# A change to a kernel

A Trainium2 kernel in raw Bass. Each change is traced through the code before it is run; then its result is given, and at the end why.

## The inputs

From the reference program:

~~~python
D_MODEL = 2048
BATCH = 1
SEQ = 256
DEPTH = 1
CHUNK = 64
CONV_WIDTH = D_MODEL
CONV_K = 3
SSM_WIDTH = D_MODEL // 2
SSM_GROUP = 16
SSM_GROUPS = SSM_WIDTH // SSM_GROUP
SSM_STATE = 64
DT_MIN = 0.001
DT_MAX = 0.1
RMS_EPS = 1e-6
_SIZES = (CONV_WIDTH, CONV_WIDTH, CONV_WIDTH, CONV_WIDTH,
          SSM_WIDTH, SSM_WIDTH,
          D_MODEL, D_MODEL)
N_IN = int(sum(_SIZES))
SPLITS = tuple(int(s) for s in np.cumsum(_SIZES)[:-1])
HEAD_DIM = 64
ATTN_WIDTH = D_MODEL // 2
RWKV_WIDTH = D_MODEL - ATTN_WIDTH
N_ATTN_HEADS = ATTN_WIDTH // HEAD_DIM
N_RWKV_HEADS = RWKV_WIDTH // HEAD_DIM
DILATED_PATTERNS = ((128, 1), (512, 4), (2048, 16))
REL_BUCKETS = 32
REL_MAX_DIST = 2048
RWKV_DECAY_RANK = max(32, int(round(1.8 * RWKV_WIDTH ** 0.5 / 32)) * 32)
RWKV_A_RANK = max(32, int(round(1.8 * RWKV_WIDTH ** 0.5 / 32)) * 32)
RWKV_GATE_RANK = max(32, int(round(0.6 * RWKV_WIDTH ** 0.8 / 32)) * 32)
IN_COLS = 3 * ATTN_WIDTH + RWKV_COLS
GN_EPS = 64e-5
def setup_inputs(seed=0):
    out = dict(first_inputs(seed))
    for name, value in second_inputs(seed + 1).items():
        if name != "x":
            out[name + "_2"] = value
    return out
def setup_inputs(seed=0):
    import zlib
    import numpy as np
    out = dict(_drawn_inputs(seed))
    spreads = {}
    factors = {'norm_g': 4.303,
     'a_re': 64.0,
     'a_im': 64.0,
     'log_dt': 64.0,
     'b_re': 64.0,
     'b_im': 64.0,
     'c_re': 64.0,
     'c_im': 64.0,
     'b_glu': 64.0,
     'rwkv_w_up_2': 2.884,
     'rwkv_a0_2': 3.196,
     'rwkv_k_k_2': 28.604,
     'rwkv_ln_w_2': 2.88,
     'rwkv_ln_b_2': 7.432}
    for name, (base, spread) in spreads.items():
        noise = np.random.default_rng([zlib.crc32(name.encode()), seed]).standard_normal(out[name].shape)
        drawn = base * np.exp(spread * noise) if base else spread * noise
        out[name] = __import__('jax').numpy.asarray(drawn.astype(out[name].dtype))
    for name, factor in factors.items():
        out[name] = (out[name] * factor).astype(out[name].dtype)
    return out
~~~

## The kernel

This version passes the check below. Parts that the changes do not touch are left out, as marked.

~~~python
import math
from contextlib import ExitStack
import numpy as np
import concourse.bass as bass
# ... lines 5 to 10 stand in the diff
P = 128
L = 256
D = 2048
KB = D // P
SSM = 1024
SB = SSM // P
STATE_TILES = 64 * 64 // P
TPB = STATE_TILES // SB
EPS = 1e-6
FFN = 5632
FB = FFN // P
HEADS = 16
PAIRS = HEADS // 2
CH = 64
NCH = L // CH
INV = 16
DECAY_SCALE = math.exp(-0.5)
GN_EPS = 64e-5
ATTN_SCALE = 64 ** -0.5
ROUND = 1.5 * 2.0 ** 23
TWO_PI = 2 * math.pi
SIN_SCALE = 6.283185
PI_A = 6.28125
PI_B = 0.0019350051879882812
PI_C = TWO_PI - PI_A - PI_B
U = 1024
RING = 4
STREAM = [("u", 8, 16), ("zb", 8, 16), ("conv", 64, 160), ("gb", 16, 32), ("outa", 16, 32), ("glu", 8, 8),
          ("outb", 16, 16), ("wo", 16, 32), ("lora", 3, 6), ("rkv", 24, 48), ("qkv", 0, 48),
          ("wouta", 0, 16), ("woutb", 16, 16), ("ffn", 88, 176), ("down", 16, 96)]
UNIT0, BLOCK0 = {}, {}
_u = _b = 0
for _n, _blk, _units in STREAM:
    UNIT0[_n], BLOCK0[_n] = _u, _b
    _u += _units
    _b += _blk
UNITS_MAIN = UNIT0["down"]
UNITS = _u
PCOLS = {}
_c = 0
for _n, _w in [("norm_g", 16), ("conv0", 16), ("conv1", 16), ("conv2", 16), ("final_g", 16),
               ("norm1", 16), ("norm2", 16), ("final2", 16), ("b_glu", 8), ("d_skip", 8),
               ("mix_rkv", 24), ("mix_lo", 3), ("w0", 8), ("a0", 8), ("k_k", 8), ("k_a", 8),
               ("r_k", 8), ("ln_w", 8), ("ln_b", 8), ("a_re", 32), ("a_im", 32), ("log_dt", 32)]:
    PCOLS[_n] = (_c, _w)
    _c += _w
NPAR = _c
# ... lines 58 to 64 stand in the diff
NCONST = _c
class At:
    def __init__(self, c, m=0, i=None):
        self.c, self.m, self.i = c, m, i
    def __add__(self, k):
        return At(self.c + k, self.m, self.i)
    def v(self, k=0):
        return self.c + k if self.i is None else self.i * self.m + (self.c + k)
    def turns(self, ring, k=0):
        assert self.m % ring == 0
        n = self.c // ring + k
        return n if self.i is None else self.i * (self.m // ring) + n
class Links:
    def __init__(self, eng, sem):
        self.eng, self.sem, self.base, self.k, self.per, self.i = eng, sem, 0, 0, 0, None
    def __call__(self, ins):
        self.k += 1
        ins.then_inc(self.sem, 1)
        self.wait()
    def wait(self):
        n = self.base + self.k
        self.eng.wait_ge(self.sem, n if self.i is None else self.i * self.per + n)
    def loop(self, i, per, start=0):
        self.turned = self.base + self.k
        self.base, self.k, self.i, self.per = self.turned - per * start, 0, i, per
    def done(self, turns):
        assert self.k == self.per, f"the loop's body has {self.k} links"
        self.base, self.k, self.i = self.turned + self.per * turns, 0, None
def hybrid_kernel(nc, wmain, wdown, bst_dram, cst_dram, par_dram, const_dram, x_dram, lora_dram,
                  gup_dram, bias_dram, out_dram):
    ctx = ExitStack()
    with ctx:
        base = -(-nc.sbuf_base // 64) * 64
        ctx.enter_context(nc.sbuf_tensor("arena", [P, nc.sbuf_usable_end // 4 - base // 4 - 32], F32))
        K = 1024
        def at(name, offset, shape, dtype=F32):
            return nc.alloc_sbuf_tensor_at(name, [P, *shape], dtype, offset=base + offset)
        def sem(name):
            return ctx.enter_context(nc.semaphore(name))
        raw = at("w_raw", 0, [RING, U])
        whi = at("w_hi", 16 * K, [RING, U], F32R)
        wlo = at("w_lo", 32 * K, [RING, U], F32R)
# ... lines 107 to 112 stand in the diff
        acc = at("acc", small + 2 * K, [2, L])
        tz = at("tz", small + 4 * K, [2, L])
        gt = at("gt", small + 6 * K, [2, L])
        f = at("f_val", small + 8 * K, [2, L])
        tmp = at("tmp", small + 10 * K, [2, L])
        sq = at("sq", small + 12 * K, [2, L])
        gg = at("gg", small + 14 * K, [KB])
        phi = at("phi", small + 14 * K + 64, [STATE_TILES])
        rho = at("rho", small + 14 * K + 192, [STATE_TILES])
        work = small + 14 * K + 320
        def wk(name, kb, shape, dtype=F32):
            assert base + work + kb * K + 4 * int(np.prod(shape)) <= nc.sbuf_usable_end, name
            return at(name, work + int(kb * K), shape, dtype)
        def hilo(name, kb, blocks):
            t = wk(name, kb, [2, blocks, L], F32R)
            return t, t[:, 0, :, :], t[:, 1, :, :]
        xs, xh, xl = hilo("xs", 0, KB)
        yas, yah, yal = hilo("yas", 32, KB)
        ug = at("u_then_gelu", 48 * K, [SB, L])
        szb = at("silu_zb", 56 * K, [SB, L])
        sga = wk("gate_a", 64, [KB, L])
        sqx = wk("sqx", 64, [KB, L])
        sgb = wk("sig_gb", 80, [KB, L])
        vbuf = tz[:, 0, :]
        convv = sq[:, 0, :]
        convc = wk("conv_cgv", 119, [L + 2])
        ones0, eps0 = gt[:, 0, 0:P], gt[:, 1, 0:1]
        cosi = wk("cos_t", 80, [TPB, L])
        sini = wk("sin_t", 84, [TPB, L])
        turn = wk("turns", 88, [TPB, L])
        frac = wk("turn_frac", 92, [TPB, L])
        bstage, ustage = wk("b_stage", 96, [2, P]), wk("u_stage", 97, [L])
        m1, m2, whole_turns = wk("m1", 100, [2, L]), wk("m2", 102, [2, L]), wk("whole_turns", 100, [TPB, L])
        gs = [wk("g_scan", 104, [2, L]), acc]
        o1, o2 = turn[:, 0:2, :], turn[:, 2:4, :]
        hs = wk("h_state", 106, [2, 2, L])
        cstage = wk("c_stage", 110, [TPB, 2, 32])
        cp = wk("c_prime", 111, [SB, TPB, 2, 32])
        craw = wk("c_raw", 32, [2, STATE_TILES, 32])
        cw = wk("c_work", 40, [2, STATE_TILES, 32])
        sv = {n: wk("s_" + n, 48 + i / 8, [STATE_TILES]) for i, n in enumerate(
            ["dt", "theta", "kk", "t0", "t1", "t2", "abs", "sin", "cos", "er", "den", "lr", "li",
             "kre", "kim", "nkim"])}
        ybs, ybh, ybl = hilo("ybs", 0, SB)
        yos, yoh, yol = hilo("yos", 48, SB)
        ms, mh, ml = hilo("ms", 0, KB)
        ns, nh, nl = hilo("ns", 32, KB)
        lora = wk("lora_up", 88, [1024])
        zs = wk("z_shift", 92, [L + 2])
        lo = wk("lora_lo", 94, [L])
        sgl = sq
        zr = wk("rkv", 64, [24, L])
        qkv = wk("qkv", 88, [6, L])
        aa = wk("a_gate", 0, [8, L])
        sw = wk("sig_w", 8, [8, L])
        abr = wk("ar_hat", 16, [2, 8, L])
        ba, br = abr[:, 0, :, :], abr[:, 1, :, :]
        bb = wk("b_hat", 112, [8, L])
        rs, en = wk("kk_root", 96, [8, L]), wk("e_neg", 104, [8, L])
        kr, rr, vr = zr[:, 0:8, :], zr[:, 8:16, :], zr[:, 16:24, :]
        pc = at("chunk_decay", small + 8 * K + 256, [8, NCH])
        gup = wk("g_up", 112, [2, 1024])
        bkc = wk("bk_chunk", 32, [8, 2, CH])
        ga, *grs = (wk(n, o, [2, 8, CH]) for n, o in (("g_a", 88), ("g_r_even", 36), ("g_r_odd", 92)))
        st = wk("stack", 48, [8, 2, CH])
        bkt = wk("bk_tokens", 52, [8, P])
        mat = {n: wk("m_" + n, o, [8, CH]) for n, o in [
            ("n", 96), ("f", 98), ("nt", 40), ("w", 42), ("n2", 44), ("n2t", 46), ("n4", 56),
            ("n4t", 58), ("md", 60)]}
        xv = at("x_chunk", small + 6 * K, [8, CH])
        state = wk("state", 62, [8, CH])
        gnt = wk("gn_tmp", 32, [8, L])
        gsb = wk("out_gate", 48, [8, L])
        vt = wk("v_tok", 100, [2, P])
        pt = wk("p_t", 97, [2, 384])
        biasb = at("bias", small + 2 * K, [2, 2, 384])
        eb = wk("e_val", 94, [2, 384])
        mxs = at("row_max", small + 8 * K, [2, 2, 2, 4])
        x3s, x3h, x3l = hilo("x3s", 0, KB)
        atth, attl = wk("att_h", 0, [8, L], F32R), wk("att_l", 101, [8, L], F32R)
        rwh, rwl = wk("rwkv_h", 40, [8, L], F32R), wk("rwkv_l", 56, [8, L], F32R)
        acts, ah, al = hilo("act", 32, FB)
        main = ctx.enter_context(nc.psum_tensor("ps_main", [P, 4, 512], F32))
        aux = ctx.enter_context(nc.psum_tensor("ps_aux", [P, 4, 512], F32))
        def par_c(name, j):
            c, w = PCOLS[name]
            if isinstance(j, int):
                return par[:, c + j:c + j + 1]
            return par[:, bass.ds(j + c, 1)]
        def cst(name):
            c, w = CCOLS[name]
            return const[:, c:c + w]
        w_loaded = [sem(f"w_loaded{s}") for s in range(RING)]
        hi_ready, lo_ready, unit_used = sem("hi_ready"), sem("lo_ready"), sem("unit_used")
        bank_free = [sem(f"bank_free{b}") for b in range(4)]
        x_loaded = [sem(f"x_loaded{c}") for c in range(4)]
        par_loaded, const_loaded, c_loaded = sem("par_loaded"), sem("const_loaded"), sem("c_loaded")
        dve_link, act_link, pool_link = sem("dve_link"), sem("act_link"), sem("pool_link")
        xsq_ready, acc_ready, ssq_ready, root_ready = sem("xsq_ready"), sem("acc_ready"), sem("ssq_ready"), sem("root_ready")
        xg_ready, xn_ready, xhi_ready, xs_ready = sem("xg_ready"), sem("xn_ready"), sem("xhi_ready"), sem("xs_ready")
        u_staged, ones_ready, c_prime, ga_copied, ga_sig = sem("u_staged"), sem("ones_ready"), sem("c_prime"), sem("ga_copied"), sem("ga_sig")
        ybh_ready, f_ready, mh_ready, x_again = sem("ybh_ready"), sem("f_ready"), sem("mh_ready"), sem("x_again")
        in_ready = sem("in_ready")
        rstd_ready, rstd2_ready = sem("rstd_ready"), sem("rstd2_ready")
        gate_out = sem("gate_out")
        s_act, s_dve = sem("scan_par_act"), sem("scan_par_dve")
        scan_const = sem("scan_const")
        b_loaded, c_staged, turns_ready, frac_ready, trig_ready = (
            sem("b_loaded"), sem("c_staged"), sem("turns_ready"), sem("frac_ready"), sem("trig_ready"))
        bu_ready, bu_used, h_ready, h_used, y_used = sem("bu_ready"), sem("bu_used"), sem("h_ready"), sem("h_used"), sem("y_used")
        gs_ready = sem("gs_ready")
        ya_ready, gelu_ready, yb_ready, glu_out, yo_ready, m_ready = (
            sem("ya_ready"), sem("gelu_ready"), sem("yb_ready"), sem("glu_out"), sem("yo_ready"), sem("m_ready"))
        res_ready, sq_ready = sem("res_ready"), sem("sq_ready")
        out_stored = sem("out_stored")
        norm_sum, norm_root, ms_ready = sem("norm_sum"), sem("norm_root"), sem("ms_ready")
        lora_loaded, gup_loaded = sem("lora_loaded"), sem("gup_loaded")
        lo_shifted, lo_act, up_mm, up_act = sem("lo_shifted"), sem("lo_act"), sem("up_mm"), sem("up_act")
        affine_par, act_log, rkv_out, kk_ready, kk_clamped, kk_root, kk_unit = (
            sem(n) for n in ("affine_par", "act_log", "rkv_out", "kk_ready", "kk_clamped", "kk_root", "kk_unit"))
        affine_ready, decay_sum, decay_excl, decay_exp, rk_ready, bonus_ready, head_mm = (
            sem(n) for n in ("affine_ready", "decay_sum", "decay_excl", "decay_exp", "rk_ready", "bonus_ready", "head_mm"))
        staged, core_mm, core_act, core_dve = sem("staged"), sem("core_mm"), sem("core_act"), sem("core_dve")
        core_pre, core_start = sem("core_pre"), sem("core_start")
        fin_mm, fin_act, fin_dve, gu_mm = sem("fin_mm"), sem("fin_act"), sem("fin_dve"), sem("gu_mm")
        gate_sb = sem("gate_sb")
        bias_loaded = [sem("bias_loaded0"), sem("bias_loaded1")]
        bias_ready, sc_mm, vt_mm, vt_sb, e_ready, max_ready, p_ready, pn_ready, pt_mm, pt_sb, o_mm, att_ready = (
            sem(n) for n in ("bias_ready", "sc_mm", "vt_mm", "vt_sb", "e_ready", "max_ready", "p_ready",
                             "pn_ready", "pt_mm", "pt_sb", "o_mm", "att_ready"))
        rwkv_ready, act_ready = sem("rwkv_ready"), sem("act_ready")
        out_ready = sem("out_ready")
        qk_free, bonus_out = [sem("qk_free0"), sem("qk_free1")], sem("bonus_out")
        wa_free, x3h_ready = [sem("wa_free0"), sem("wa_free1")], sem("x3h_ready")
        def down_width(u):
            return U if u < 5 else U // 2
        def hrow(h):
            return slice(64 * h, 64 * h + 64)
        GO = 1
        SCAN_BU, SCAN_IN, SCAN_Y = (0, 3), (0, 1, 4, 5), (5, 9)
        KINDS = ("za", "v", "cg", "bg", "ga") * 2
        def conv_bank(p):
            return p - p // 5
        PIECES = ((0, 2), (2, 4), (4, 8), (8, 12), (12, 16))
        MM = {n: k + 1 for k, n in enumerate(
            ["n2", "n2t", "vt", "n4", "n4t", "w2", "n8", "w4", "bkt", "w8", "x", "qt", "q", "md", "q2", "g0", "g1",
             "g2", "mt", "n", "sa", "y", "s"])}
        DV = {n: k + 1 for k, n in enumerate(
            ["n2t", "n4t", "w2", "w4", "w8", "qt", "t1", "gm0", "g1", "gm1", "sa", "nf", "w1", "y", "s"])}
        AC = {n: k + 1 for k, n in enumerate(["n2", "vt", "n4", "n8", "bkt", "x", "q", "md", "q2", "mt"])}
        MM_NEXT, DV_NEXT = ("g0", "g2", "n", "s"), ("gm0", "gm1", "nf", "w1", "s")
        A, B, C = [aux[:, 0], aux[:, 1]], [aux[:, 2], aux[:, 3]], [main[:, 2], main[:, 3]]
        OUT = {"n2": A, "n2t": C, "vt": B, "n4": A, "n4t": C, "w2": B, "n8": A, "w4": C, "bkt": B, "w8": A, "x": C,
               "qt": B, "q": A, "md": C, "q2": B, "g1": C, "mt": A, "n": C, "sa": B, "y": A}
        G0, G2, S = aux[:, 0:2, :], aux[:, 2:4, :], aux[:, 2, :]
        PART = (4, 4, 4, 2, 2)
        def steps(names, left_out, name, last):
            order = list(names)
            k, n = order.index(name), 1
            while last and k - n >= 0 and order[k - n] in left_out:
                n += 1
            return n
        block = ctx.enter_context(nc.Block())
        @block.sync
        def _(sp):
            for c in (0, 2):
                sp.dma_start(x[:, 4 * c:4 * c + 4, :], x_dram[:, 4 * c:4 * c + 4, :]).then_inc(x_loaded[c], 16)
            sp.wait_ge(x_loaded[0], 16)
            for s in range(RING):
                sp.dma_start(raw[:, s, :], wmain[s]).then_inc(w_loaded[s], 16)
            sp.dma_start(const[:, :], const_dram).then_inc(const_loaded, 16)
# ... lines 284 to 306 left out
        def _(pool):
# ... lines 308 to 363 left out
            link.done(SB - 1)
# ... lines 365 to 372 left out
            def add_count(i, s):
                pool.wait_ge(bias_loaded[s], i * 16 + 16)
                nc.gpsimd.tensor_tensor(biasb[:, s, :, :], biasb[:, s, :, :],
                                        cst("lncount").unsqueeze(1).to_broadcast([P, 2, 384]), ALU.add)\
# ... lines 377 to 393 left out
        def _(act):
# ... lines 395 to 433 left out
            for b in range(8):
# ... lines 435 to 441 left out
                if b == 2:
# ... lines 443 to 447 left out
                    nc.scalar.activation(sv["cos"][:, :], sv["abs"][:, :], ACT.Sin, scale=-SIN_SCALE,
                                         bias=cst("halfpi")).then_inc(s_act, 1)
# ... lines 450 to 459 left out
            def angles(i):
                c, _ = CCOLS["iota"]
# ... lines 462 to 465 left out
            def trig(i):
# ... lines 467 to 470 left out
                nc.scalar.activation(cosi[:, :, :], cosi[:, :, :], ACT.Sin, scale=-SIN_SCALE,
                                     bias=cst("halfpi")).then_inc(trig_ready, 1)
            n0, g0 = UNIT0["conv"], BLOCK0["conv"]
            def conv(i, i0, last=False):
                for p, kind in enumerate(KINDS):
# ... lines 476 to 495 left out
                    elif kind == "ga":
# ... lines 497 to 509 left out
            links.done(SB - 1)
# ... lines 511 to 555 left out
            def root(src, dst, scale, eps="eps"):
                nc.scalar.activation(dst, src, ACT.Sqrt, bias=cst(eps), scale=scale).then_inc(norm_root, 1)
# ... lines 558 to 573 left out
            for b in range(24):
# ... lines 575 to 586 left out
                if b in (9, 10):
                    act.wait_ge(up_act, 8)
                    act.wait_ge(affine_par, 1)
                    for j in range(4 * b - 36, 4 * b - 32):
                        ins = nc.scalar.activation(ba[:, j, :], aa[:, j, :], ACT.Identity, bias=gg[:, j:j + 1],
                                                   scale=par_c("k_a", j))
                    ins.then_inc(affine_ready, 1)
                if b == 11:
                    act.wait_ge(decay_sum, 1)
                    nc.scalar.activation(en[:, :, :], br[:, :, :], ACT.Exp, scale=DECAY_SCALE).then_inc(decay_exp, 1)
                if b == 12:
                    act.wait_ge(decay_excl, 1)
                    nc.scalar.activation(br[:, :, :], br[:, :, :], ACT.Exp, scale=-DECAY_SCALE).then_inc(decay_exp, 1)
# ... lines 600 to 653 left out
            def core(i, last):
                def copy(name, dst):
                    act.wait_ge(core_mm, i * len(MM) + MM[name] + GO)
                    for h in range(2):
                        ins = nc.scalar.activation(dst[hrow(h), :, :].rearrange("p j n -> p (j n)"),
                                                   OUT[name][h][hrow(h), :], ACT.Copy)
# ... lines 660 to 664 left out
                for h in range(2):
                    ins = nc.scalar.activation(st[hrow(1 - h), :, h, :], OUT["vt"][h][hrow(1 - h), :]
                                               .rearrange("p (j n) -> p j n", n=CH), ACT.Copy)
# ... lines 668 to 672 left out
                for h in range(2):
                    ins = nc.scalar.activation(bkt[:, 4 * h:4 * h + 4, :].rearrange("p j n -> p (j n)"), OUT["bkt"][h], ACT.Copy)
# ... lines 675 to 695 left out
            for c in range(4):
                act.wait_ge(fin_mm, 4 + c + 1)
                nc.scalar.activation(four(gnt, c), aux[:, c, :], ACT.Ln, bias=cst("gneps"), scale=1.0 / 64)\
# ... lines 699 to 747 left out
        def _(dve):
# ... lines 749 to 909 left out
            link.done(SB - 1)
# ... lines 911 to 971 left out
            link.done(4)
# ... lines 973 to 1000 left out
            c, _ = CCOLS["inchunk"]
            inchunk = const[:, c:c + L]
            c, _ = PCOLS["k_a"]
            V.tensor_scalar(gg[:, 0:8], par[:, c:c + 8], -1.0, 1.0, ALU.mult, ALU.add).then_inc(affine_par, 1)
            for b in range(24):
# ... lines 1006 to 1013 left out
                if b in (8, 9):
                    dve.wait_ge(up_act, 8)
                    for j in range(4 * b - 32, 4 * b - 28):
                        ins = V.tensor_tensor_scan(br[:, j, :], inchunk, sw[:, j, :], 0.0, ALU.mult, ALU.add)
                    if b == 9:
                        ins.then_inc(decay_sum, 1)
                if b == 10:
                    dve.wait_ge(decay_sum, 1)
                    V.tensor_tensor(sw[:, :, :], br[:, :, :], sw[:, :, :], ALU.subtract).then_inc(decay_excl, 1)
# ... lines 1023 to 1028 left out
                if b == 13:
                    dve.wait_ge(affine_ready, 2)
                    dve.wait_ge(kk_ready, 8)
                    link(V.tensor_tensor(kr, kr, ba[:, :, :], ALU.mult))
# ... lines 1033 to 1038 left out
                if b == 17:
                    dve.wait_ge(decay_exp, 3)
                    link(V.scalar_tensor_tensor(ba[:, :, :], bb[:, :, :], -1.0, sw[:, :, :], ALU.mult, ALU.mult))
                if b == 19:
                    link(V.tensor_tensor(bb[:, :, :], aa[:, :, :], en[:, :, :], ALU.mult))
                if b == 20:
                    link(V.tensor_copy(pc[:, :, :], br[:, :, :].rearrange("p j (c t) -> p j c t", t=CH)[:, :, :, CH - 1]))
                    link(V.tensor_tensor(br[:, :, :], br[:, :, :], rr, ALU.mult))
# ... lines 1047 to 1051 left out
            def stage(i):
                t = tokens(i)
                for h in range(2):
                    V.tensor_copy(bkc[hrow(h), :, h, :], bb[hrow(h), :, t])
                    ins = V.tensor_copy(bkc[hrow(h), :, 1 - h, :], kr[hrow(h), :, t])
                ins.then_inc(staged, 1)
            def tokens(i):
                return slice(i * CH, (i + 1) * CH) if isinstance(i, int) else bass.ds(i * CH, CH)
# ... lines 1060 to 1105 left out
            def mask(name, h):
                c, w = CCOLS[name]
                return const[hrow(h), c:c + w].unsqueeze(1).to_broadcast([64, 8, w])
            def flat(t, h):
                return t[hrow(h), :, :].rearrange("p j n -> p (j n)")
            def heads(bank_, h):
                return bank_[h][hrow(h), :].rearrange("p (j n) -> p j n", n=CH)
            def masked_products(h, banks, r):
                cm, _ = CCOLS["maskg"]
                both = banks.rearrange("p b (j n) -> p (b j) n", n=P)
                m = const[:, cm:cm + P].unsqueeze(1).to_broadcast([P, 8, P])
                V.tensor_tensor(ga[:, h, :, :], both[:, :, 0:CH], m[:, :, 0:CH], ALU.mult)
                return V.tensor_tensor(r[:, h, :, :], both[:, :, CH:P], m[:, :, CH:P], ALU.mult)
            def diagonal_and_rest(banks, which=(0, 1)):
                for h in which:
                    V.tensor_tensor(mat["n"][hrow(h), :, :], heads(banks, h), mask("mdiag", h), ALU.mult)
                    V.tensor_tensor(mat["f"][hrow(h), :, :], heads(banks, h), mask("moff", h), ALU.mult)
                    ins = V.tensor_tensor(mat["nt"][hrow(h), :, :], ga[hrow(h), h, :, :], mask("mdiagt", h), ALU.mult)
                return ins
            cm, _ = CCOLS["eye64"]
            eye = const[:, cm:cm + CH].unsqueeze(1).to_broadcast([P, 8, CH])
# ... lines 1127 to 1131 left out
            masked_products(0, main[:, 0:2, :], grs[0])
            dve.wait_ge(core_pre, 2)
            link(masked_products(1, main[:, 2:4, :], grs[0]))
            outputs(PAIRS - 1)
            link(V.memset(state[:, :, :], 0.0))
# ... lines 1137 to 1153 left out
            def chunk(i, last=False):
                def mm(name):
                    dve.wait_ge(core_mm, i * len(MM) + MM[name] + GO)
                def done(name, ins):
                    ins.then_inc(core_dve, steps(DV, DV_NEXT, name, last))
                    dve.wait_ge(core_dve, i * len(DV) + DV[name])
                def take(name, dst):
                    mm(name)
                    for h in range(2):
                        ins = V.tensor_copy(flat(dst, h), OUT[name][h][hrow(h), :])
                    done(name, ins)
                def plus(name, dst, old):
                    mm(name)
                    for h in range(2):
                        ins = V.tensor_tensor(flat(dst, h), flat(old, h), OUT[name][h][hrow(h), :], ALU.add)
                    done(name, ins)
# ... lines 1170 to 1174 left out
                for h in range(2):
                    V.memset(st[hrow(h), :, h, :], 0.0)
# ... lines 1177 to 1184 left out
                done("t1", V.tensor_tensor(mat["n2t"][:, :, :], mat["nt"][:, :, :], eye, ALU.add))
                if not last:
                    mm("g0")
                    done("gm0", masked_products(0, G0, grs[(i + 1) % 2]))
                plus("g1", mat["n4t"], mat["n2t"])
                wout_lo()
                if not last:
                    mm("g2")
                    done("gm1", masked_products(1, G2, grs[(i + 1) % 2]))
                    wout_add()
                    mm("n")
                    diagonal_and_rest(OUT["n"], (0,))
                mm("sa")
                for h in range(2):
                    ins = V.tensor_copy(st[hrow(h), :, h, :], heads(OUT["sa"], h))
                done("sa", ins)
                if not last:
                    done("nf", diagonal_and_rest(OUT["n"], (1,)))
                    done("w1", V.tensor_tensor(mat["w"][:, :, :], mat["nt"][:, :, :], eye, ALU.add))
# ... lines 1204 to 1207 left out
                for h in range(2):
                    ins = V.tensor_copy(vr[hrow(h), :, tokens(i)], heads(OUT["y"], h))
                done("y", ins)
                if not last:
                    mm("s")
                    link(V.tensor_tensor(state[:, :, :], state[:, :, :],
                                         S.rearrange("p (j n) -> p j n", n=CH), ALU.add))
                    done("s", V.tensor_tensor(state[:, :, :], state[:, :, :], pc[:, :, i:i + 1].to_broadcast([P, 8, CH]),
# ... lines 1216 to 1283 left out
            link.done(FB // 2 - 1)
# ... lines 1285 to 1311 left out
        def _(pe):
# ... lines 1313 to 1389 left out
            with pe.Fori(0, SB) as i:
                for p, kind in enumerate(KINDS):
# ... lines 1392 to 1396 left out
                    if kind == "ga":
# ... lines 1398 to 1423 left out
            def norm_total(n, w):
                pe.wait_ge(acc_ready, n - 1)
                nc.tensor.matmul(aux[:, 3, 0:w], cst("ones"), acc[:, :, :].rearrange("p a n -> p (a n)")[:, 0:w],
# ... lines 1427 to 1445 left out
                nc.tensor.matmul(aux[:, 2 + j % 2, 0:L], lora[64:128, cols], lo[64:128, :], start=True, stop=True)\
                    .then_inc(up_mm, 1)
            def over_heads(src):
                for c in range(4):
                    ins = nc.tensor.matmul(aux[:, c, :], cst("hones"), src[:, 2 * c:2 * c + 2, :]
                                           .rearrange("p j n -> p (j n)"), start=True, stop=True)
                return ins
            for b in range(8, 12):
                column(At(n0 + 2 * b), At(g0 + b), ns)
            pe.wait_ge(kk_ready, 8)
            pe.wait_ge(up_act, 8)
            over_heads(rs).then_inc(head_mm, 1)
            with pe.Fori(3, 6) as i:
                for b in range(4):
                    column(At(n0 + 2 * b, 8, i), At(g0 + b, 4, i), ns)
            pe.wait_ge(bonus_ready, 1)
            pe.wait_ge(kk_clamped, 1)
            over_heads(rs).then_inc(head_mm, 1)
            def pair_scores(p):
                g = 3 * (p % 2)
                q, k = qkv[:, g, :], qkv[:, g + 1, :]
                for b in (3 * p + 1, 3 * p + 2):
                    pe.wait_ge(qk_free[b % 2], b // 2 + 1)
                pe.wait_ge(e_ready, 2 * p + GO)
                for h in range(2):
                    out = main[:, 2 + h, :]
                    nc.tensor.matmul(out[:, 0:P], q[hrow(h), 0:P], k[hrow(h), 0:P], start=True, stop=True)
                    ins = nc.tensor.matmul(out[:, P:384], q[hrow(h), P:L], k[hrow(h), :], start=True, stop=True)
                ins.then_inc(sc_mm, 1)
            def pair_values(p):
                if p >= 2:
                    pe.wait_ge(att_ready, p - 1 + GO)
                for b in range(2):
                    ins = nc.tensor.transpose(aux[:, 2 + p % 2, L + b * P:L + (b + 1) * P],
                                              qkv[:, 3 * (p % 2) + 2, b * P:(b + 1) * P], cst("ident"))
                ins.then_inc(vt_mm, 1)
            def pair_probs(p):
                pe.wait_ge(pn_ready, 2 * p + 2)
                pe.wait_ge(pt_sb, p + GO)
                for h in range(2):
                    for b in range(3):
                        ins = nc.tensor.transpose(aux[:, h, b * P:(b + 1) * P], eb[:, h, b * P:(b + 1) * P], cst("ident"))
                ins.then_inc(pt_mm, 1)
            def pair_output(p):
                pe.wait_ge(pt_sb, p + 1 + GO)
                pe.wait_ge(vt_sb, p + 1)
                for h in range(2):
                    out = aux[hrow(h), 2 + p % 2, 0:L]
                    nc.tensor.matmul(out, vt[:, 0, hrow(h)], pt[:, h, 0:L], start=True, stop=False)
                    ins = nc.tensor.matmul(out[:, P:L], vt[:, 1, hrow(h)], pt[:, h, L:384], start=False, stop=True)
                ins.then_inc(o_mm, 1)
            for g in range(BLOCK0["qkv"] - 3, BLOCK0["qkv"] - 1):
                pe.wait_ge(bank_free[g % 4], g // 4 + 1)
            n0 = UNIT0["qkv"]
            for b in range(24):
                s, c = divmod(b, 3)
                if b >= 2:
                    pe.wait_ge(qk_free[b % 2], b // 2)
                whole(At(n0 + 2 * b), main[:, b % 2, 0:L], ns)
                if b == 3:
                    for g in (BLOCK0["qkv"] - 4, BLOCK0["qkv"] - 1):
                        pe.wait_ge(bank_free[g % 4], g // 4 + 1)
                    pe.wait_ge(bonus_out, 2)
                if c == 0 and s >= 1:
                    pair_scores(s - 1)
                    pair_values(s - 1)
                    if s >= 2:
                        pair_output(s - 2)
                if c == 2 and s >= 1:
                    pair_probs(s - 1)
            cm, _ = CCOLS["eye64"]
            def toks(i):
                return slice(i * CH, (i + 1) * CH)
            def every_head(banks, fn):
                for j in range(8):
# ... lines 1521 to 1526 stand in the diff
                                           bkc[hrow(h), j, :, :].rearrange("p a n -> p (a n)"),
                                           abr[hrow(h), :, j, toks(i)], start=True, stop=True)
                return ins
            def a_with_b(i, banks):
                return every_head(banks, lambda j, h: (ba[hrow(h), j, toks(i)], bkc[hrow(h), j, h, :]))
            pair_scores(PAIRS - 1)
            pair_values(PAIRS - 1)
            pair_output(PAIRS - 2)
            pe.wait_ge(staged, 1)
            for b in range(2):
                pe.wait_ge(qk_free[b], 12)
            with_a_and_r(0, 0, main[:, 0:2, :]).then_inc(core_pre, 1)
            pair_probs(PAIRS - 1)
            with_a_and_r(0, 1, main[:, 2:4, :]).then_inc(core_pre, 1)
            pair_output(PAIRS - 1)
            a_with_b(0, A).then_inc(core_pre, 1)
            pe.wait_ge(att_ready, PAIRS + GO)
            n0 = UNIT0["wouta"]
            blocks = [0]
            def wout(count):
                for _ in range(count):
                    j, k = divmod(blocks[0], 8)
                    s, out, w = (n0 + j) % RING, main[:, j % 2, 0:L], slice(k * P, k * P + P)
                    if k == 0:
                        pe.wait_ge(lo_ready, n0 + j + 1)
                        if j >= 2:
                            pe.wait_ge(wa_free[j % 2], j // 2)
                    nc.tensor.matmul(out, whi[:, s, w], atth[:, k, :], start=(k == 0), stop=False)
                    nc.tensor.matmul(out, whi[:, s, w], attl[:, k, :], start=False, stop=False)
                    ins = nc.tensor.matmul(out, wlo[:, s, w], atth[:, k, :], start=False, stop=(k == 7))
                    if k == 7:
                        ins.then_inc(unit_used, 1)
                    blocks[0] += 1
            for i in range(NCH):
                last = i == NCH - 1
                def dv(name, back=0):
                    pe.wait_ge(core_dve, (i - back) * len(DV) + DV[name])
                def ac(name):
                    pe.wait_ge(core_act, i * len(AC) + AC[name])
                def done(name, ins):
                    ins.then_inc(core_mm, steps(MM, MM_NEXT, name, last))
                def prod(name, w, v):
                    done(name, every_head(OUT[name], lambda j, h: (mat[w][hrow(h), j, :], mat[v][hrow(h), j, :])))
                if i:
                    dv("w1", 1)
                    dv("y", 1)
                else:
                    pe.wait_ge(core_start, 1)
                prod("n2", "nt", "n")
                prod("n2t", "n", "nt")
                if i:
                    dv("s", 1)
                for j in range(8):
                    for h in range(2):
                        ins = nc.tensor.matmul(OUT["vt"][h][hrow(1 - h), j * CH:(j + 1) * CH], vr[hrow(h), j, toks(i)],
                                               const[hrow(h), cm:cm + CH], start=True, stop=True)
                done("vt", ins)
                wout(2)
                ac("n2")
                dv("n2t")
                prod("n4", "n2t", "n2")
                prod("n4t", "n2", "n2t")
                ac("vt")
                prod("w2", "n2", "w")
                wout(2)
                ac("n4")
                dv("n4t")
                prod("n8", "n4t", "n4")
                wout(2)
                dv("w2")
                prod("w4", "n4", "w")
                for j in range(8):
                    ins = nc.tensor.transpose(OUT["bkt"][j // 4][:, (j % 4) * P:(j % 4 + 1) * P],
                                              bkc[:, j, :, :].rearrange("p a n -> p (a n)"), cst("ident"))
                done("bkt", ins)
                wout(2)
                ac("n8")
                dv("w4")
# ... lines 1605 to 1616 stand in the diff
                prod("qt", "f", "w")
                prod("q", "w", "f")
                ac("x")
                done("md", every_head(OUT["md"], lambda j, h: (mat["w"][hrow(h), j, :], const[hrow(h), cm:cm + CH])))
                wout(2 if not last else 1)
                dv("qt")
                ac("q")
                prod("q2", "nt", "n")
                if not last:
                    pe.wait_ge(staged, i + 2)
                    done("g0", with_a_and_r(i + 1, 0, G0))
                    wout(1)
                else:
                    wout(2)
                ac("q2")
                dv("t1")
                ac("md")
                prod("g1", "n4", "n2t")
                if not last:
                    done("g2", with_a_and_r(i + 1, 1, G2))
                wout(2)
                if not last:
                    dv("gm0")
                dv("g1")
                prod("mt", "md", "n4t")
                if not last:
                    wout(2)
                    done("n", a_with_b(i + 1, OUT["n"]))
                    wout(3)
                    dv("gm1")
                else:
                    wout(2)
                ac("mt")
                done("sa", every_head(OUT["sa"], lambda j, h: (mat["n2"][hrow(h), j, :], xv[hrow(h), j, :])))
# ... lines 1651 to 1662 stand in the diff
                        for h in range(2):
                            ins = nc.tensor.matmul(S[hrow(h), j * CH:(j + 1) * CH], bkt[:, j, hrow(h)], st[:, j, h, :],
                                                   start=True, stop=True)
                    done("s", ins)
                    wout(6)
                assert blocks[0] == 8 * sum(PART[:i + 1])
            pe.wait_ge(core_dve, (NCH - 1) * len(DV) + DV["y"])
            def sum_heads(src, c):
                nc.tensor.matmul(aux[:, c, :], cst("hones"), src[:, 2 * c:2 * c + 2, :].rearrange("p j n -> p (j n)"),
                                 start=True, stop=True).then_inc(fin_mm, 1)
            def gate_block(j):
                cols = slice(j * P, (j + 1) * P)
                out = main[:, 2 + j // 2 % 2, (j % 2) * L:(j % 2 + 1) * L]
                nc.tensor.matmul(out, gup[:, 0, cols], sgl[:, 0, :], start=True, stop=False)
                nc.tensor.matmul(out, gup[0:32, 1, cols], sgl[0:32, 1, :], start=False, stop=True).then_inc(gu_mm, 1)
            for c in range(4):
                sum_heads(vr, c)
            pe.wait_ge(gup_loaded, 16)
            for j in range(4):
                gate_block(j)
            wout(8)
            for c in range(4):
                pe.wait_ge(fin_act, c + 1)
                sum_heads(gnt, c)
            for j in range(4, 8):
                pe.wait_ge(gate_sb, j // 2 - 1)
                gate_block(j)
            wout(8)
            assert blocks[0] == 8 * KB
            pe.wait_ge(gate_sb, 4)
            for b in range(2):
                pe.wait_ge(wa_free[b], KB // 2)
            n0, g0 = UNIT0["woutb"], BLOCK0["woutb"]
            for b in range(KB):
                free(At(g0 + b))
                unit(At(n0 + b), bank(At(g0 + b)), (rwh, rwl), 0, 8, True, True, (rwkv_ready, 0, 2) if b == 0 else None)
            n0, g0 = UNIT0["ffn"], BLOCK0["ffn"]
            for b in range(4):
                column(At(n0 + 2 * b), At(g0 + b), x3s, (in_ready, KB) if b == 0 else None)
                if b == 0:
                    norm_total(3, L)
            with pe.Fori(1, FB // 2) as i:
                for b in range(4):
                    column(At(n0 + 2 * b, 8, i), At(g0 + b, 4, i), x3s)
            n0, g0 = UNIT0["down"], BLOCK0["down"]
            pe.wait_ge(act_ready, FB)
            with pe.Fori(0, KB // 4) as i:
                for b in range(4):
                    g = At(g0 + b, 4, i)
                    free(g)
                    for u in range(6):
                        unit(At(n0 + 6 * b + u, 24, i), bank(g), acts, 8 * u, down_width(u) // P, u == 0, u == 5)
            norm_total(4, L)
def _columns(w, cols):
    k = w.shape[0] // P
    return w[:, cols].reshape(k, P, P).transpose(1, 0, 2).reshape(P, k * P)
def _units(w, cols):
    return list(_columns(w, cols).reshape(P, -1, U).transpose(1, 0, 2))
def _rows(v):
    return np.asarray(v).reshape(-1, P).T
def _stream(w_in, w_out_a, w_glu, w_out_b, w_o, w_in_2, w_out_2, w_gate_up):
    def blk(start, j):
        return slice(start + j * P, start + (j + 1) * P)
    v, bg, cg, za, u, zb, ga, gb = (0, 2048, 4096, 6144, 8192, 9216, 10240, 12288)
    out = []
    for j in range(8):
        out += _units(w_in, blk(u, j))
    for j in range(8):
        out += _units(w_in, blk(zb, j))
    for j in range(16):
        for start in (za, v, cg, bg, ga):
            out += _units(w_in, blk(start, j))
    for j in range(16):
        out += _units(w_in, blk(gb, j))
    for j in range(16):
# ... lines 1738 to 1769 left out
def _constants():
    c = np.zeros((P, NCONST), np.float32)
    def put(name, a):
        at, w = CCOLS[name]
        c[:a.shape[0], at:at + w] = a
    n, m = np.arange(P)[:, None], np.arange(P)[None, :]
    put("iota", np.tile(np.arange(L, dtype=np.float32), (P, 1)))
    put("inchunk", np.tile((np.arange(L) % CH > 0).astype(np.float32), (P, 1)))
# ... lines 1778 to 1781 left out
    s, t = n % CH, m % CH
    put("maskg", np.where(m < CH, s < t, s <= t).astype(np.float32))
    n, m = np.arange(CH)[:, None], np.arange(CH)[None, :]
    put("mdiag", np.tile(((m < n) & (m // INV == n // INV)).astype(np.float32), (2, 1)))
    put("mdiagt", np.tile(((m > n) & (m // INV == n // INV)).astype(np.float32), (2, 1)))
    put("moff", np.tile((m // INV < n // INV).astype(np.float32), (2, 1)))
    put("eye64", np.tile(np.eye(CH), (2, 1)))
    d = _spans()
    count = (d >= 0).astype(int) * ((d <= 128).astype(int) + (d % 4 == 0) + (d % 16 == 0))
    put("lncount", np.where(count > 0, np.log(np.maximum(count, 1)), -1e30))
    put("halfpi", np.full((P, 1), math.pi / 2))
    put("eps", np.full((P, 1), EPS))
    put("gneps", np.full((P, 1), GN_EPS))
    return c
def _layout(a):
# ... lines 1797 to 1812 left out
    def put(name, v):
        at, w = PCOLS[name]
        par[:, at:at + w] = _rows(v)
# ... lines 1816 to 1855 left out
~~~

## The check

Each version is built for the chip and then run in the instruction-level simulator with its race detector on. The run must end, and the outputs must be finite and agree with the reference within bounds. A version can fail by a data race, a semaphore race, a deadlock, NaN or inf, wrong values, a read of memory that it has not written, or a refusal by the build. The simulator fills memory that was never written with NaN and refuses most reads of bytes that still belong to an earlier tile.

## Change 1, to the kernel above

~~~diff
--- before.py
+++ after.py
@@ -5,6 +5,7 @@
 from concourse import mybir
 F32 = mybir.dt.float32
 F32R = mybir.dt.float32r
+BF16 = mybir.dt.bfloat16
 ALU = mybir.AluOpType
 ACT = mybir.ActivationFunctionType
 AX = mybir.AxisListType
@@ -58,7 +59,7 @@
 CCOLS = {}
 _c = 0
 for _n, _w in [("iota", 256), ("inchunk", 256), ("ones", 128), ("hones", 128), ("ident", 128), ("maskg", 128),
-               ("mdiag", 64), ("mdiagt", 64), ("moff", 64), ("eye64", 64), ("lncount", 384), ("halfpi", 1), ("eps", 1),
+               ("mdiag", 64), ("mdiagt", 64), ("moff", 64), ("eye64", 64), ("lncount", 384), ("zero", 32), ("halfpi", 1), ("eps", 1),
                ("gneps", 1), ("round", 1)]:
     CCOLS[_n] = (_c, _w)
     _c += _w
@@ -107,6 +108,8 @@
         x = at("x_res", 48 * K, [KB, L])
         par = at("par", 64 * K, [NPAR])
         const = at("const", 66 * K, [NCONST])
+        zero_b = at("zero_b", 66 * K + 4 * CCOLS["zero"][0], [CH], BF16)
+        mask_b = at("mask_b", 66 * K + 4 * CCOLS["inchunk"][0], [8 * CH], BF16)
         small = 73 * K
         rstd = at("rstd", small, [L])
         rstd2 = at("rstd2", small + 1 * K, [L])
@@ -1521,6 +1524,17 @@
                     for h in range(2):
                         ins = nc.tensor.matmul(banks[h][hrow(h), j * CH:(j + 1) * CH], *fn(j, h), start=True, stop=True)
                 return ins
+            def by_halves(banks, fn):
+                for h in range(2):
+                    nc.tensor.matmul(banks[h][hrow(h), :], zero_b[hrow(h), :], mask_b[hrow(h), :], start=True, stop=False)
+                for j in range(8):
+                    for h in range(2):
+                        nc.tensor.matmul(banks[h][hrow(h), j * CH:(j + 1) * CH], *fn(j, h), start=False, stop=False)
+            def by_whole(banks, fn):
+                for j in range(8):
+                    for h in range(2):
+                        ins = nc.tensor.matmul(banks[h][hrow(h), j * CH:(j + 1) * CH], *fn(j, h), start=False, stop=(j == 7))
+                return ins
             def with_a_and_r(i, h, banks):
                 for j in range(8):
                     ins = nc.tensor.matmul(banks[:, j // 4, (j % 4) * P:(j % 4 + 1) * P],
@@ -1605,12 +1619,8 @@
                 prod("w8", "n2", "w")
                 wout(1)
                 ac("bkt")
-                for j in range(8):
-                    for h in range(2):
-                        out = OUT["x"][h][hrow(h), j * CH:(j + 1) * CH]
-                        nc.tensor.matmul(out, ba[hrow(h), j, toks(i)], state[hrow(h), j, :], start=True, stop=False)
-                        ins = nc.tensor.matmul(out, ga[:, h, j, :], st[:, j, h, :], start=False, stop=True)
-                done("x", ins)
+                by_halves(OUT["x"], lambda j, h: (ba[hrow(h), j, toks(i)], state[hrow(h), j, :]))
+                done("x", by_whole(OUT["x"], lambda j, h: (ga[:, h, j, :], st[:, j, h, :])))
                 if not last:
                     wout(2)
                 dv("w8")
@@ -1651,12 +1661,8 @@
                 if not last:
                     wout(3)
                 dv("sa")
-                for j in range(8):
-                    for h in range(2):
-                        out = OUT["y"][h][hrow(h), j * CH:(j + 1) * CH]
-                        nc.tensor.matmul(out, state[hrow(h), j, :], br[hrow(h), j, toks(i)], start=True, stop=False)
-                        ins = nc.tensor.matmul(out, st[:, j, h, :], grs[i % 2][:, h, j, :], start=False, stop=True)
-                done("y", ins)
+                by_halves(OUT["y"], lambda j, h: (state[hrow(h), j, :], br[hrow(h), j, toks(i)]))
+                done("y", by_whole(OUT["y"], lambda j, h: (st[:, j, h, :], grs[i % 2][:, h, j, :])))
                 if not last:
                     wout(2)
                     for j in range(8):
~~~

### Trace

1. The diff, hunk by hunk.
- Hunk 1 adds the name `BF16`.
- Hunk 2 inserts `("zero", 32)` into `CCOLS`. This moves `halfpi`, `eps`, `gneps` and `round` up by 32 columns and grows `NCONST`.
- Hunk 3 adds two bf16 SBUF tensors on bytes of `const`: `zero_b` [128, 64] and `mask_b` [128, 512].
- Hunk 4 adds `by_halves` (one whole-bank matmul per half with `start=True`, then 16 matmuls with `start=False`) and `by_whole` (16 matmuls with `start=False`).
- Hunk 5 uses them for `OUT["x"]` = C = `main[:, 2]`, `main[:, 3]`.
- Hunk 6 uses them for `OUT["y"]` = A = `aux[:, 0]`, `aux[:, 1]`.
- No semaphore, wait or increment count is altered.

2. Size of `const`. The columns are iota 0, inchunk 256, ones 512, hones 640, ident 768, maskg 896, mdiag 1024, mdiagt 1088, moff 1152, eye64 1216, lncount 1280, zero 1664, halfpi 1696, eps 1697, gneps 1698, round 1699. `NCONST` is 1700, or 6800 bytes. `const` starts at `66 * K` and `small = 73 * K`, which leaves 7168 bytes, so 368 are spare. `_constants` sizes its array by `NCONST` and `put` looks offsets up in `CCOLS`, so the moved columns follow. `zero` has no `put` and keeps `np.zeros`.

3. Addresses and contents of the new tensors.
- `zero_b` sits at 67584 + 6656 = 74240 and covers 128 bytes, columns 1664..1695. All values are 0.
- `mask_b` sits at 67584 + 1024 = 68608 and covers 1024 bytes, columns 256..511, exactly `inchunk`.
- Each fp32 1.0 (0x3F800000) reads as bf16 0.0 and 1.0, and each 0.0 as two zeros. All values are finite, so the product with zero weights is 0 and not NaN.
- Both offsets are multiples of 64 from a 64-aligned `base`, which meets element alignment.

4. Who writes these bytes, and under which name? The only writer is `sp.dma_start(const[:, :], const_dram).then_inc(const_loaded, 16)`, which names `const`. No instruction writes `zero_b` or `mask_b` under their own names. Is this a read of bytes that still belong to another tile? The simulator refuses most reads of bytes that still belong to an earlier tile.
- The kernel aliases other tensors through `at`, for example `xs`, `ybs`, `ms` and `aa` at work offset 0. In the printed lines such tensors are written under their own name before use, as in `V.memset(state[:, :, :], 0.0)` and the copies into `bkc` and `pc`. They therefore say nothing about this case.
- Against the suspicion: the kernel is raw Bass without pools, all three tensors live in one `arena` for the whole run, and `const` is never retired. TensorE reads `const[hrow(h), cm:cm + CH]` for "md" right after "x". The bytes are initialised and hold the intended values.
- The Trainium skill does not say whether ownership follows the name of a tensor placed at a fixed address.
- On the printed lines, the last writer of the bytes is `const` and the reader is a different tensor. This suspicion stays open.

5. Ordering against the constant load. ScalarE's wait on `const_loaded` lies in lines left out. The chain visible here is `dv("w4")`, a VectorE step that follows VectorE's reads of `mask(...)` and `eye` from `const`. The new reads come far downstream of the DMA. No printed line writes `inchunk` afterwards; the scan at `b in (8, 9)` only reads it.

6. Legality of the new matmul. For h = 0, `zero_b[0:64, :]` is [64, 64], `mask_b[0:64, :]` is [64, 512], and the output `main[0:64, 2, :]` is [64, 512] fp32, exactly one bank. For h = 1 all three start at partition 64 and the output is in bank 3. The row position matches the operands' start partition and the column position matches the output's. Both inputs are bf16 and PSUM is written in fp32.

7. Written-bits for "x", chunk i = 0. By the Trainium skill, "PSUM — Partial Sum Buffer", a `start=True` matmul clears the bits of the bank on the quadrants it writes, then sets them on the columns it writes.
- h = 0: bank 2, quadrants 0 and 1, all 512 columns become 0 with bits set.
- h = 1: bank 3, quadrants 2 and 3, likewise.
- j = 0 adds `ba·state` into columns 0..63, j = 4 into 256..319, j = 7 into 448..511.
- `by_whole` adds `ga·st` onto the same columns.
- No other `start=True` lands between them. `wout` uses `main[:, j % 2]`, banks 0 and 1, and is not called inside the sequence.

The sums equal the old ones. `stop` is set only at j = 7, for both h, and the same page says that flag changes nothing on the hardware. Chunks 1..3 repeat the pattern with `toks(i)`; "y" does the same in `aux` banks 0 and 1.

8. Neighbours on TensorE: do row tiles collide? That page warns that different row tiles of one tiling mode must not write one bank × quadrant together.
- In `by_halves`, h = 0 uses rows 0..63 into one bank and h = 1 uses rows 64..127 into the other, so each bank sees a single row tile.
- At the switch, the last half matmul for h = 0 (K = 64) is followed two instructions later by a K = 128 matmul into the same bank. A full-row matmul occupies the rows the half used, so this is not a pair of distinct row tiles in one mode. The old code made the same switch 16 times; the new code makes it once per bank.
- The matmuls before the zeroing pair are "w8" (bank pair A) for "x" and "sa" (pair B) for "y", which are other banks.

9. Cross-engine order on the banks. The zeroing matmul touches the partitions and columns that the old 16 outputs covered together, and it stands after the same waits.
- For "x", C last held "w4", read by VectorE; `dv("w4")` precedes it. At i = 0 that waits for `core_dve` ≥ 4, at i = 3 for 45 + 4 = 49.
- For "y", A last held "mt", read by ScalarE; `ac("mt")` precedes it, with `core_act` ≥ 10·i + 10.
- `dv("sa")` still stands before the reads of `st`.

The removed blocks held no waits.

10. Increments. `done("x", ...)` and `done("y", ...)` receive the last matmul of `by_whole` (j = 7, h = 1). The Trainium skill, "TensorE: Matmul & The Clock Gate", states that matmuls finish in program order, so the signal covers all 34 matmuls. The `core_mm` counts are as before, and neither a deadlock nor a semaphore race arises.

11. Weighing. Space, legality, written-bits, bank order and semaphores all close. The riskiest new access is the TensorE read of `zero_b` and `mask_b`. The DMA into `const` fills those bytes with correct values, but under another name, and no printed line writes them as `zero_b` or `mask_b`. If refused, the refusal would occur on every schedule, at the first `by_halves` of chunk 0. The forecast is a refused read of bytes held by `const`, with a pass as the real alternative should ownership go by address.

Verdict before the run: it reads memory that it has not written, or goes out of bounds (chance of passing: 40 in 100).

### Result

The version read memory that it had not written, or went out of bounds.

~~~text
RuntimeError: Attempt to read data for sbuf tensor zero_b_55 (id: 13) accessed memory that's potentially conflicting with
  - const_54 (line 102, 
~~~

## Trying a fix

Step 4 found this fault: `zero_b` (id 13 in the message) is read on bytes filled only by the DMA into `const`. `mask_b` repeats the slip. The message is cut after line 102. The zeroing matmul needs operands read through `const`; its fp32 columns supply both.

~~~diff
--- before.py
+++ after.py
@@ -60,5 +60,5 @@
 _c = 0
 for _n, _w in [("iota", 256), ("inchunk", 256), ("ones", 128), ("hones", 128), ("ident", 128), ("maskg", 128),
-               ("mdiag", 64), ("mdiagt", 64), ("moff", 64), ("eye64", 64), ("lncount", 384), ("zero", 32), ("halfpi", 1), ("eps", 1),
+               ("mdiag", 64), ("mdiagt", 64), ("moff", 64), ("eye64", 64), ("lncount", 384), ("zero", 64), ("halfpi", 1), ("eps", 1),
                ("gneps", 1), ("round", 1)]:
     CCOLS[_n] = (_c, _w)
@@ -109,6 +109,4 @@
         par = at("par", 64 * K, [NPAR])
         const = at("const", 66 * K, [NCONST])
-        zero_b = at("zero_b", 66 * K + 4 * CCOLS["zero"][0], [CH], BF16)
-        mask_b = at("mask_b", 66 * K + 4 * CCOLS["inchunk"][0], [8 * CH], BF16)
         small = 73 * K
         rstd = at("rstd", small, [L])
@@ -1527,5 +1525,5 @@
             def by_halves(banks, fn):
                 for h in range(2):
-                    nc.tensor.matmul(banks[h][hrow(h), :], zero_b[hrow(h), :], mask_b[hrow(h), :], start=True, stop=False)
+                    nc.tensor.matmul(banks[h][hrow(h), :], cst("zero")[hrow(h), :], const[hrow(h), 0:8 * CH], start=True, stop=False)
                 for j in range(8):
                     for h in range(2):
~~~

Both operands now carry the name under which the DMA wrote them. `zero` with 64 columns makes `NCONST` 1732, or 6928 of 7168 bytes. The moving columns 0..511 are `iota` and `inchunk`, all finite, so each bank still starts at 0. Shapes stay [64, 64] and [64, 512], in fp32 as the neighbouring matmuls are. No count moves. A hidden second fault could lie in the `start=False` groups, but their columns and quadrants are all covered by the zeroing matmul. Chance of passing: 88 in 100.

The patched version passed the check.

The run confirms that the zeroing matmul and the `start=False` groups give right values once both operands are read through `const`; it was not run on a chip. The patch cures the fault and adds no wait. It keeps `by_halves` and `by_whole` but gives up the bf16 operands: the zeroing matmul is now fp32, `zero` takes 32 more columns, and `BF16` is left unused. The widened columns and the new operands were not run apart. Reading through `const` is one way to meet the rule, not the only conceivable one: an operand tensor written under its own name before the read, as the other aliased tensors in the printed lines are, was not tried.

## Why change 1 failed

The deciding rule comes from the check's description and the run: most reads through one allocated tensor are refused while their bytes belong to another. Before the change, the printed lines read the constants through `cst` or slices of `const`, the tensor that the DMA wrote. The refused addresses were initialised, so only the checker objects; neither version ran on a chip.

The trace in hindsight. Step 4 decided it: "the last writer of the bytes is `const` and the reader is a different tensor". It also places "md" right after "x", although "qt" and "q" stand between them. The message settles the doubt left open there: ownership follows the allocated tensor, not the address, even inside one `arena`.

One sentence of step 8 is false, without effect on the verdict. The matmuls directly before the zeroing pair are those of `wout(1)` for "x" and, in chunks 0 to 2, of `wout(3)` for "y", not "w8" and "sa". They write `main` banks 0 and 1, which are still other banks.

The patched version keeps `by_halves` and `by_whole`, which supports steps 7, 9 and 10 in the simulator only. Its zeroing matmul is fp32, not the bf16 form of step 6. Step 5 rested on left-out lines for ScalarE's wait on `const_loaded`. Step 8 rested on an inference, that a K = 64 matmul followed by a K = 128 matmul into one bank does not collide; the simulator pass leaves it open for the chip.

To carry over. When a change allocates a second tensor at a fixed address over data already written, in the same dtype or another, and reads it, check which tensor name last wrote those bytes. The simulator refused the read under the new name and accepted a read through slices of the tensor that was written, in its own dtype.
